# A change to a kernel

A Trainium2 kernel in Tile. Each change is traced through the code before it is run; then its result is given, and at the end why.

## The inputs

From the reference program:

~~~python
D_MODEL = 1024
BATCH = 1
SEQ = 256
DEPTH = 2
D_FF = 2816
EPS = 1e-6
NSA_HEADS = 8
NSA_KV_GROUPS = 2
HEAD_DIM = 64
NSA_WIDTH = NSA_HEADS * HEAD_DIM
KV_WIDTH = NSA_KV_GROUPS * HEAD_DIM
CMP_BLOCK = 32
CMP_STRIDE = 16
CMP_HIDDEN = 128
SLC_BLOCK = 64
RATIO = SLC_BLOCK // CMP_STRIDE
SLC_TOP_N = 16
WINDOW = 512
Q_BLOCK = 128
FORCE_BONUS = 1e4
CONV_WIDTH = 512
CONV_K = 3
IN_SIZES = (NSA_WIDTH, 3 * NSA_HEADS, KV_WIDTH, KV_WIDTH, KV_WIDTH, KV_WIDTH,
            KV_WIDTH, KV_WIDTH, CONV_WIDTH, CONV_WIDTH, CONV_WIDTH)
IN_COLS = sum(IN_SIZES)
IN_SPLITS = tuple(int(s) for s in np.cumsum(IN_SIZES)[:-1])
MIX_OUT = NSA_WIDTH + CONV_WIDTH
RWKV_HEAD = 64
RWKV_HEADS = D_MODEL // RWKV_HEAD
DECAY_LORA = 64
AAA_LORA = 64
GATE_LORA = 128
LNX_EPS = 64e-5
kernel_name = "hybrid_nsa_shortconv_rwkv7_macaron"
~~~

The reference program's inputs, by name, type and shape:

~~~text
x: float32 [1, 256, 1024]
l0_ffn1_pre_g: float32 [1024]
l0_ffn1_post_g: float32 [1024]
l0_ffn1_w_gate: float32 [1024, 2816]
l0_ffn1_w_up: float32 [1024, 2816]
l0_ffn1_w_down: float32 [2816, 1024]
l0_mix_pre_g: float32 [1024]
l0_mix_post_g: float32 [1024]
l0_w_in: float32 [1024, 2840]
l0_cmp_pe_k: float32 [32, 64]
l0_cmp_w1_k: float32 [2048, 128]
l0_cmp_w2_k: float32 [128, 64]
l0_cmp_pe_v: float32 [32, 64]
l0_cmp_w1_v: float32 [2048, 128]
l0_cmp_w2_v: float32 [128, 64]
l0_conv_w: float32 [3, 512]
l0_conv_b: float32 [512]
l0_w_out: float32 [1024, 1024]
l0_ffn2_pre_g: float32 [1024]
l0_ffn2_post_g: float32 [1024]
l0_ffn2_w_gate: float32 [1024, 2816]
l0_ffn2_w_up: float32 [1024, 2816]
l0_ffn2_w_down: float32 [2816, 1024]
l1_ffn1_pre_g: float32 [1024]
l1_ffn1_post_g: float32 [1024]
l1_ffn1_w_gate: float32 [1024, 2816]
l1_ffn1_w_up: float32 [1024, 2816]
l1_ffn1_w_down: float32 [2816, 1024]
l1_mix_pre_g: float32 [1024]
l1_mix_post_g: float32 [1024]
l1_mu: float32 [6, 1024]
l1_w_r: float32 [1024, 1024]
l1_w_k: float32 [1024, 1024]
l1_w_v: float32 [1024, 1024]
l1_w_o: float32 [1024, 1024]
l1_w0: float32 [1024]
l1_w_dec1: float32 [1024, 64]
l1_w_dec2: float32 [64, 1024]
l1_a0: float32 [1024]
l1_w_a1: float32 [1024, 64]
l1_w_a2: float32 [64, 1024]
l1_w_g1: float32 [1024, 128]
l1_w_g2: float32 [128, 1024]
l1_k_k: float32 [1024]
l1_k_a: float32 [1024]
l1_r_k: float32 [16, 64]
l1_lnx_g: float32 [1024]
l1_lnx_b: float32 [1024]
l1_ffn2_pre_g: float32 [1024]
l1_ffn2_post_g: float32 [1024]
l1_ffn2_w_gate: float32 [1024, 2816]
l1_ffn2_w_up: float32 [1024, 2816]
l1_ffn2_w_down: float32 [2816, 1024]
~~~

## The kernel

This version passes the check below. Parts that the changes do not touch are left out, as marked.

~~~python
from contextlib import ExitStack, contextmanager
from math import prod
import concourse.bass as bass
import concourse.tile as tile
from concourse import mybir
from concourse.masks import make_identity
F32 = mybir.dt.float32
F32R = mybir.dt.float32r
AF = mybir.ActivationFunctionType
ALU = mybir.AluOpType
AX = mybir.AxisListType.X
PSUM = bass.MemoryType.PSUM
P = 128
D = 1024
S = 256
KD = D // P
FF = 2816
KF = FF // P
EPS = 1e-6
KAPPA = 0.6065306597126334
def row_bcast(ap, n):
    return bass.AP(tensor=ap.tensor, offset=ap.offset, ap=[[0, P], [1, n]])
class Trunk:
    PIN = 15
    LAST = 4
    LEAD = (0, 4)
    SHQ = 2
    SH0 = 2
    PROJ = "fccfccccfcccmmfcmcfmmffcfcmfmfcmffcfffccmmmmffccc"
    ATT = "ffafaffafaffaaaafffaafffaafaaafaaafaafffaaafafafaffaffafffaafafafaafffaaafaaaafffffaffaafa"
    RE = 1
    VPIN = 5
    HSV = (0, 2, 3, 4, 7)
    HPIN = 1
    PRE = 14
    CA = 6
    CB = 11
    FILL = "vvvz-vvtvvvbvvvhth-vvvvtthvtvtvv-h-vv-h-"
    TAIL = ("vvvgvz0xxvxx0A00gAggsB0eA000aAy1a1y1a1aa1yBy11b1bb2B22b2B2b222ocpocc33cc33p3d/3dooddodqooo"
            "ooooooq")
    WIDE = (1, 3)
    MA = ()
    HP = ((1, 0),)
    def __init__(self, tc, A, es):
        self.tc, self.nc, self.A = tc, tc.nc, A
        pool = lambda name, bufs, **kw: es.enter_context(tc.tile_pool(name=name, bufs=bufs, **kw))
        self.const = pool("const", 1)
        self.nlo = 0
        self.lead = None
        self.raws = pool("raws", 4)
        self.up = pool("up", 18)
        self.bp = pool("bp", 8)
        self.xp = pool("xp", 4)
        self.small = pool("small", 1)
        self.gains = pool("gains", 2)
        self.ps_mm = pool("ps_mm", 4, space=PSUM)
        self.ps_fl = pool("ps_fl", 2, space=PSUM)
        self.ps_tr = pool("ps_tr", 2, space=PSUM)
        self.ident = self.const.tile([P, P], F32, name="ident")
        make_identity(self.nc, self.ident)
        self.nhalf = self.const.tile([P, 1], F32, name="nhalf")
        self.nc.vector.memset(self.nhalf, -0.5)
        self.x = [self.const.tile([P, D], F32, name=f"x{m}") for m in range(2)]
    def bank(self):
        return self.ps_mm.tile([P, 512], F32, name="mm")
    def fbank(self):
        return self.ps_fl.tile([P, 512], F32, name="fl")
    def tbank(self):
        return self.ps_tr.tile([P, 512], F32, name="tr")
    def u(self, dt=F32):
        return self.up.tile([P, 1024], dt, name="u")
    def b8(self, dt=F32):
        return self.bp.tile([P, 2048], dt, name="b8")
    def b8k(self, dt=F32):
        return self.b8(dt)[:, :2048].rearrange("p (k s) -> p k s", s=S)
    def xn(self):
        return self.xp.tile([P, 1024], F32, name="xn")
    def sm(self, name, *shape, bufs=1):
        return self.small.tile([P] + list(shape), F32, name=name, bufs=bufs)
    def behind(self, engine):
        traced = self.nc.cur_bb.bb.instructions
        return self.tc.issue_after(next(i for i in reversed(traced) if i.engine == engine))
    @contextmanager
    def pe_after(self, ins):
        traced = self.nc.cur_bb.bb.instructions
        n = len(traced)
        yield
        for i in traced[n:]:
            if i.engine == mybir.EngineType.PE:
                self.tc.add_manual_dep(i, ins.ins.name, mybir.DependencyInfo(
                    mybir.DependencyClass.Sync, mybir.DependencyReason.DATA))
    @contextmanager
    def pe_in_order(self):
        traced = self.nc.cur_bb.bb.instructions
        n = len(traced)
        yield
        prev = None
        for i in traced[n:]:
            if i.engine == mybir.EngineType.PE:
                if prev is not None:
                    self.tc.add_manual_dep(i, prev.name, mybir.DependencyInfo(
                        mybir.DependencyClass.NoSync, mybir.DependencyReason.DATA))
                prev = i
    def paced(self, main, fill):
        for ins in main:
            step = object()
            with self.pe_after(ins) if ins is not None else ExitStack():
                step = next(fill, step)
    def packed(self):
        t = self.small.tile([P, 1296], F32, name="pk")
        used = [0]
        def piece(*shape):
            o, n = used[0], prod(shape)
            used[0] += n
            assert used[0] <= 1296
            ap = t[:, o:o + n]
            return ap if len(shape) == 1 else ap.rearrange({2: "p (a b) -> p a b", 3: "p (a b c) -> p a b c"}[len(shape)],
                                                           **dict(zip("ab", shape)))
        return piece
    def load_x(self, m):
        for sl in self.HALF:
            self.nc.sync.dma_start(self.x[m][:, sl], self.A["x"][0, m * P:(m + 1) * P, sl])
    def store_x(self, m):
        if m < 0:
            return
        for sl in self.HALF:
            self.nc.sync.dma_start(self.A["out"][0, m * P:(m + 1) * P, sl], self.x[m][:, sl])
    def gain_cols(self, name):
        nc = self.nc
        row, col, pt = self.xn()[0:KD, 0:P], self.sm("gcol", KD), self.tbank()
        nc.sync.dma_start(row, self.A[name].rearrange("(k p) -> k p", p=P))
        nc.tensor.transpose(pt[:, :KD], row, self.ident[0:KD, 0:KD])
        nc.vector.tensor_copy(col, pt[:, :KD])
        return col
    def hl_tiles(self):
        return [self.b8(F32R).rearrange("p (k i s) -> p k i s", k=4, i=2) for _ in range(2)]
    def hl(self, t, k, s=slice(0, S)):
        return tuple(t[k // 4][:, k % 4, i, s] for i in range(2))
    def norm_in(self, gname):
        hilo = []
        def start(m, first=False):
            if m < 0:
                hilo.extend([(self.gain_cols if first else self.gain)(gname), *self.hl_tiles()])
                return
            g, *hl = hilo
            if g.shape[1] == KD:
                self.hT_split(self.pre_norm(m), hl, m, g)
            else:
                self.hT_split(self.pre_norm(m, g), hl, m)
        return hilo, start
    def gain(self, name):
        t = self.gains.tile([P, D], F32, name="gain")
        self.nc.sync.dma_start(t, row_bcast(self.A[name], D))
        return t
    def kview(self, name):
        return self.A[name].rearrange("(k p) f -> p k f", p=P)
    def split(self, src, hi, lo):
        self.nc.scalar.activation(hi, src, AF.Copy)
        return self.nc.vector.tensor_sub(lo, src, hi.bitcast(F32))
    def split_u(self, src):
        n = src.shape[1]
        hi, lo = (self.u(F32R)[:, :n * src.shape[2]].rearrange("p (a b) -> p a b", a=n) for _ in range(2))
        self.nlo += 1
        if n == 1 and src.shape[2] == 512:
            if self.nlo % 3 == 0:
                self.nc.vector.tensor_copy(hi, src)
                self.nc.gpsimd.tensor_sub(lo, src, hi.bitcast(F32))
            else:
                self.split(src, hi, lo)
            return hi, lo
        pool = self.share and self.nlo % self.share == 0
        self.nc.scalar.activation(hi, src, AF.Copy)
        ax = 1 if n > 1 else 2
        m = src.shape[ax] // (2 if pool else 1)
        for i in range(0, src.shape[ax], m):
            c = (slice(None),) * ax + (slice(i, i + m),)
            (self.nc.gpsimd if pool else self.nc.vector).tensor_sub(lo[c], src[c], hi[c].bitcast(F32))
        return hi, lo
    def load_w(self, src, nk, pieces, transfers=1):
        raw = self.raws.tile([P, nk, src.shape[2]], F32, name="raw")
        n = nk // transfers
        for i in range(0, nk, n):
            self.nc.sync.dma_start(raw[:, i:i + n, :], src[:, i:i + n, :])
        n = nk // pieces
        out = []
        for i in range(pieces):
            hi, lo = self.split_u(raw[:, i * n:(i + 1) * n, :])
            out += [(hi[:, k, :], lo[:, k, :]) for k in range(n)]
        return out
    def cols(self, src, spans):
        raw = self.raws.tile([P, KD, sum(w for _, w in spans)], F32, name="raw")
        o = 0
        for c, w in spans:
            self.nc.sync.dma_start(raw[:, :, o:o + w], src[:, :, c:c + w])
            o += w
        return raw
    def split_cols(self, raw, c0, n):
        nk = min(KD, 1024 // n)
        out = []
        for k0 in range(0, KD, nk):
            hi, lo = self.split_u(raw[:, k0:k0 + nk, c0:c0 + n])
            out += [(hi[:, k, :], lo[:, k, :]) for k in range(nk)]
        return out
    def mm3(self, out, a, b, start, stop):
        mm = self.nc.tensor.matmul
        mm(out, a[0], b[0], start=start, stop=False)
        mm(out, a[0], b[1], start=False, stop=False)
        mm(out, a[1], b[0], start=False, stop=stop)
    def rstd(self, ss, eps):
        nc = self.nc
        r, r2 = self.sm("rstd", 1, bufs=8), self.sm("rstd2", 1, bufs=8)
        nc.vector.scalar_tensor_tensor(r, ss[0], eps, ss[1], op0=ALU.add, op1=ALU.add)
        nc.gpsimd.tensor_tensor(r2, r, self.nhalf, op=ALU.pow)
        return r2
    HALF = (slice(0, 512), slice(512, 1024))
    def pre_norm(self, m, g=None):
        nc = self.nc
        xn, xg = self.xn(), self.x[m] if g is None else self.xn()
        ss = []
        for sl in self.HALF:
            ss.append(self.sm("ss", 1, bufs=8))
            nc.scalar.activation(xn[:, sl], self.x[m][:, sl], AF.Square, scale=1.0 / 32, accum_out=ss[-1])
            if g is not None:
                (nc.vector if m else nc.gpsimd).tensor_tensor(xg[:, sl], self.x[m][:, sl], g[:, sl], op=ALU.mult)
        r = self.rstd(ss, EPS)
        for sl in self.HALF:
            nc.vector.tensor_scalar(xn[:, sl], xg[:, sl], r, None, op0=ALU.mult)
        return xn
    def transposed(self, src, n):
        pt = self.tbank()
        for j in range(n):
            t = self.nc.tensor.transpose(pt[:, j * P:(j + 1) * P], src[:, j * P:(j + 1) * P], self.ident)
        self.last_tr = t.ins
        return pt[:, :n * P].rearrange("p (a b) -> p a b", b=P)
    def hT_split(self, xn, t, m, g=None):
        for h in range(2):
            pt = self.transposed(xn[:, h * 512:(h + 1) * 512], 4)
            hi, lo = (t[h][:, :, i, m * P:(m + 1) * P] for i in range(2))
            if g is None:
                self.split(pt, hi, lo)
                continue
            for i in range(4):
                k = h * 4 + i
                self.nc.scalar.activation(hi[:, i], pt[:, i, :], AF.Copy, scale=g[:, k:k + 1])
                self.nc.vector.scalar_tensor_tensor(lo[:, i], pt[:, i, :], g[:, k:k + 1], hi[:, i].bitcast(F32),
                                                    op0=ALU.mult, op1=ALU.subtract)
    def post_norm(self, m, g, half):
        nc = self.nc
        c = 0.5 if half else 1.0
        t, sq, ss = self.xn(), self.xn(), []
        def take(b):
            sl = self.HALF[len(ss)]
            ss.append(self.sm("ss", 1, bufs=8))
            nc.scalar.activation(sq[:, sl], b, AF.Square, scale=1.0 / (32 * c), accum_out=ss[-1])
            r = self.rstd(ss, EPS / (c * c)) if len(ss) == 2 else None
            nc.vector.tensor_mul(t[:, sl], b, g[:, sl])
            if r is not None:
                for sl in self.HALF:
                    nc.vector.scalar_tensor_tensor(self.x[m][:, sl], t[:, sl], r, self.x[m][:, sl],
                                                   op0=ALU.mult, op1=ALU.add)
        return take
    def out_proj(self, w, a, order, split, gname, half, after, by_k=False):
        ws = {}
        gpost = self.gain(gname)
        after(-1)
        yb = {}
        def fetch(i):
            if i < len(order) and order[i] not in ws:
                ws[order[i]], ws[order[i + 1]] = self.load_w(w(order[i]), 2, 2)
        def step(i, m, hh):
            k = order[i]
            fetch(i)
            b = ws[k][0][:, hh * 512:(hh + 1) * 512], ws[k][1][:, hh * 512:(hh + 1) * 512]
            if (m, hh) not in yb:
                yb[m, hh] = self.bank() if m else self.fbank()
            self.mm3(yb[m, hh], a(k, m), b, i == 0, i == len(order) - 1)
        for i in range(split):
            for m in range(2):
                for hh in range(2):
                    step(i, m, hh)
            yield
        tail = range(split, len(order))
        take = self.post_norm(0, gpost, half)
        steps = [(i, hh) for hh in range(2) for i in tail]
        if by_k:
            steps.sort()
            for i in (0, 2):
                fetch(i)
                yield
        for i, hh in steps:
            if by_k and i % 2 == 0:
                fetch(i + 4)
            step(i, 0, hh)
            if i == len(order) - 1:
                take(yb[0, hh])
            yield
        self.last_tr = None
        after(0)
        take = self.post_norm(1, gpost, half)
        n = len(order) - self.LAST
        steps = [(i, hh) for i in range(split, n) for hh in range(2)]
        steps += [(i, hh) for hh in range(2) for i in range(n, len(order))]
        with ExitStack() as es:
            for j, (i, hh) in enumerate(steps):
                if j == self.PIN and self.last_tr is not None:
                    es.enter_context(self.tc.issue_after(self.last_tr))
                step(i, 1, hh)
                if i == len(order) - 1 and hh == 0:
                    take(yb[1, 0])
                if j % 2:
# ... lines 311 to 314 left out
    def ffn(self, p):
        hilo, start = self.norm_in(p + "_pre_g")
        return start, lambda after: self.ffn_body(p, hilo[1:], after)
    def mm_wide(self, b, w, t):
        mm = self.nc.tensor.matmul
        for k in range(KD):
            x = t[k // 4][:, k % 4]
            b2 = b.rearrange("p (i s) -> p i s", i=2)
            if k < KD - 1:
                mm(b2, w[k][0], x, start=k == 0, stop=False)
                mm(b2[:, 0], w[k][1], x[:, 0], start=False, stop=False)
            else:
                mm(b2[:, 0], w[k][1], x[:, 0], start=False, stop=False)
                mm(b2, w[k][0], x, start=False, stop=True)
    def ffn_body(self, p, ht, after):
# ... lines 330 to 332 left out
        at = []
        def h(k, m):
            return self.hl(ht, k, slice(m * P, (m + 1) * P))
        def a(k, m):
            return tuple(t[:, k % 8, m * P:(m + 1) * P] for t in at[k // 8])
        at.append((self.b8k(F32R), self.b8k(F32R)))
        ws = [[], []]
        for j, src in enumerate((wg, wu)):
            for k in range(0, KD, 4):
                q = 4 if self.lead else 1
                ws[j] += self.load_w(src[:, k:k + 4, 0:512], 4, 2 * min(q, 2), q)
                if self.lead and (j, k) == self.LEAD:
                    self.lead()
                    self.lead = None
        for m in range(2):
# ... lines 348 to 353 left out
            nc.scalar.activation(sg, bg, AF.Silu)
            nc.vector.tensor_mul(aa, bu, sg)
            hi, lo = (t[:, 0:4, m * P:(m + 1) * P] for t in at[0])
            self.split(self.transposed(aa, 4), hi, lo)
        for kb in range(4, KF, 2):
            if kb % 8 == 0:
                at.append((self.b8k(F32R), self.b8k(F32R)))
            raws = [self.cols(src, [(kb * P, 2 * P)]) for src in (wg, wu)]
            t = self.xn()
            sg, aa = t[:, :512], t[:, 512:]
            for i in range(2):
                for raw, bank, dst in ((raws[0], self.fbank, sg), (raws[1], self.bank, aa)):
                    b, dst = bank(), dst[:, i * S:(i + 1) * S]
                    self.mm_wide(b, self.split_cols(raw, i * P, P), ht)
                    nc.scalar.activation(dst, b[:, S:], AF.Copy)
                    nc.vector.tensor_add(dst, b[:, :S], dst)
            nc.scalar.activation(sg, sg, AF.Silu)
            nc.vector.tensor_mul(aa, aa, sg)
            hi, lo = (t[:, kb % 8:kb % 8 + 2, :] for t in at[kb // 8])
            self.split(aa.rearrange("p (a b) -> p a b", b=S), hi, lo)
        for _ in self.out_proj(lambda k: wd[:, k:k + 2, :], a, list(range(KF)), 14, p + "_post_g", True, after):
            pass
    def l0_mix(self):
        hilo, start = self.norm_in("l0_mix_pre_g")
        return start, lambda after: self.l0_body(hilo[1:], after)
    def l0_body(self, ht, after):
        nc, A = self.nc, self.A
        self.share = self.SHQ
        V, T, G, SC = nc.vector, nc.tensor, nc.gpsimd, nc.scalar
        ident = self.ident
        H, NB = 8, 32
        BIG = 1e30
# ... lines 386 to 389 left out
        def h(k, m):
            return self.hl(ht, k, slice(m * P, (m + 1) * P))
        def hh(k):
            return self.hl(ht, k)
        def gather(b, pairs):
            for k, (x, y) in enumerate(pairs):
                self.mm3(b, x, y, k == 0, k == KD - 1)
                if k % 2 and k < KD - 1:
                    yield
        pk1 = self.b8()[:, :1536]
# ... lines 400 to 415 left out
        raw, vw = self.cols(win, [(920, P), (1176, P)]), []
        rawg = self.cols(win, [(512, 24)])
        for k0 in range(0, KD, 3):
            n = min(3, KD - k0)
            hi, lo = (self.u(F32R)[:, :n * 280].rearrange("p (a b) -> p a b", a=n) for _ in range(2))
            for src, c in ((raw, slice(0, 256)), (rawg, slice(256, 280))):
                self.split(src[:, k0:k0 + n, :], hi[:, :, c], lo[:, :, c])
            vw += [(hi[:, k, :], lo[:, k, :]) for k in range(n)]
        def queries(m):
            b = self.fbank()
            yield from gather(b, [(h(k, m), qw[k]) for k in range(KD)])
            q = self.xn()[:, :512]
            SC.activation(q.rearrange("p (r g d) -> p r g d", g=2, r=4), b.rearrange("p (g r d) -> p r g d", g=2, r=4),
                          AF.Copy, scale=0.125)
            yield
            t = (slice(None), slice(None), slice(m * P, (m + 1) * P))
            V.tensor_copy(qT[t], self.transposed(q, 4))
            SC.activation(qhl[0][t], qT[t], AF.Copy)
            G.tensor_sub(qhl[1][t], qT[t], qhl[0][t].bitcast(F32))
            yield
        def vals(m):
            b = self.fbank()
            yield from gather(b[:, :280], [(h(k, m), vw[k]) for k in range(KD)])
            SC.activation(val[m], b[:, :256].rearrange("p (a b) -> p a b", b=P), AF.Copy)
            e = pk(3, H)
            SC.activation(e, b[:, 256:280].rearrange("p (a b) -> p b a", b=3), AF.Copy)
            eg.append(e)
            yield
        def keys():
# ... lines 445 to 453 left out
            for e in eg:
                SC.activation(e, e, AF.Exp, scale=-1.0)
                G.tensor_scalar(e, e, 1.0, None, op0=ALU.add)
            yield
        def masks():
            bias.append(self.b8()[:, :2048].rearrange("p (h s) -> p h s", h=H))
            dm = self.xn()
            dist, madd = dm[:, 0:S], dm[:, S:2 * S]
            G.iota(dist, pattern=[[-1, S]], base=P, channel_multiplier=1, allow_small_or_imprecise_dtypes=True)
            V.tensor_scalar(madd, dist, 0.0, None, op0=ALU.is_ge)
            V.tensor_scalar(madd, madd, BIG, -BIG, op0=ALU.mult, op1=ALU.add)
            for i in range(H):
                V.scalar_tensor_tensor(bias[0][:, i, :], dist, -slopes[i], madd, op0=ALU.mult, op1=ALU.add)
                yield
            G.iota(cdist, pattern=[[P, 2], [-16, NB]], base=-31, channel_multiplier=1,
                   allow_small_or_imprecise_dtypes=True)
            V.tensor_scalar(cval, cdist, 0.0, None, op0=ALU.is_ge)
            V.tensor_scalar(cadd, cval, BIG, -BIG, op0=ALU.mult, op1=ALU.add)
            for i in range(H):
                V.scalar_tensor_tensor(cbias[:, :, i, :], cdist, -slopes[i], cadd, op0=ALU.mult, op1=ALU.add)
            yield
        def features():
            raw = self.cols(win, [(536, 256)])
            w = [self.split_cols(raw, i * P, P) for i in range(2)]
            for n in "kv":
                w1[n] = self.raws.tile([P, 16, P], F32, name="raw")
# ... lines 480 to 510 left out
        def compress():
            ga, hb = {}, {}
            for n in "kv":
                hb[n] = self.bank()
                for j in range(16):
                    T.matmul(hb[n][:, :33], w1[n][:, j, :], kd[n][:, j:j + 8 * 32 + 1:8], start=j == 0, stop=j == 15)
                    if j % 4 == 3 and j < 15:
                        yield
                pc = pk(1)
                V.tensor_copy(pc, hb[n][:, 32:33])
                t = pk(2, 2, 15)
                u, u2 = t[:, 0], t[:, 1]
                V.tensor_scalar(u, hb[n][:, :32].rearrange("p (a b) -> p a b", b=16)[:, :, :15], pc, None, op0=ALU.add)
                V.tensor_mul(u2, u, u)
                V.tensor_scalar(u2, u2, 0.044715, 1.0, op0=ALU.mult, op1=ALU.add)
                V.tensor_mul(u2, u2, u)
                SC.activation(u2, u2, AF.Tanh, scale=0.7978845608028654)
                ga[n] = pk(2, NB)
                G.memset(ga[n], 0.0)
                V.tensor_scalar(u2, u2, 1.0, 0.5, op0=ALU.add, op1=ALU.mult)
                V.tensor_mul(ga[n][:, :, :15], u2, u)
                yield
# ... lines 533 to 550 left out
        def combine(m, i, ob):
            V.tensor_mul(cf[m][:, i, :], sums[m][:, i, :], eg[m][:, i, :])
            V.reciprocal(cf[m][:, i, :], cf[m][:, i, :])
            first = oa[m] is None
            if first:
                oa[m] = self.u().rearrange("p (w h d) -> p w h d", w=2, d=64)
            dst = oa[m][:, 0 if first else 1]
            V.tensor_mul(dst, ob.rearrange("p (a b) -> p a b", b=64), cf[m][:, i, :, None].to_broadcast([P, H, 64]))
            if not first:
                V.tensor_add(oa[m][:, 0], oa[m][:, 0], dst)
        def attend(m):
            L = (m + 1) * P
# ... lines 563 to 565 left out
            else:
                todo = [[(br, h0 + r) for r in range(2) for br in range(2)] for h0 in range(0, H, 2)]
            nm = [self.sm("nm", H, bufs=4) for _ in range(2)]
            def scores(pieces):
                b = self.bank()
# ... lines 571 to 577 left out
                for i, (br, h) in enumerate(pieces):
                    V.tensor_tensor_reduce(s[:, i * L:(i + 1) * L], b[:, i * L:(i + 1) * L], bias[0][:, h, S - L:],
                                           1.0, -3.0e38, ALU.add, ALU.max, nm[br][:, h:h + 1])
                h0, h1 = pieces[0][1], pieces[-1][1] + 1
                for br in sorted({br for br, _ in pieces}):
                    V.tensor_scalar(nm[br][:, h0:h1], nm[br][:, h0:h1], -1.0, None, op0=ALU.mult)
                for i, (br, h) in enumerate(pieces):
                    SC.activation(s[:, i * L:(i + 1) * L], s[:, i * L:(i + 1) * L], AF.Exp, bias=nm[br][:, h:h + 1],
                                  accum_out=sums[m][:, 1 + br, h:h + 1])
                return s, pT
            def turn(s, pT):
                SC.activation(pT.rearrange("p (a b) -> p a b", b=P), self.transposed(s, 4), AF.Copy)
            def apply(pieces, pT):
                for i, (br, h) in enumerate(pieces):
                    if br not in o:
                        o[br] = self.bank()
                    g = h // 4
                    for c in range(m + 1):
                        j = i * (m + 1) + c
                        T.matmul(o[br][:, h * 64:(h + 1) * 64], pT[:, j * P:(j + 1) * P],
                                 val[c][:, br, g * 64:(g + 1) * 64], start=c == 0, stop=c == m)
                    if h + 1 == H:
                        combine(m, 1 + br, o[br])
            n, sp = len(todo), {}
            for i in range(n + 2):
                if i < n:
# ... lines 604 to 611 left out
        def attend_cmp(m):
# ... lines 613 to 617 left out
            for g in range(2):
                V.tensor_add(sc[:, g * 4:g * 4 + 4, :], b[:, :H * NB].rearrange("p (r g n) -> p g r n", g=2, n=NB)[:, g],
                             cbias[:, m, g * 4:g * 4 + 4, :])
            mx = self.sm("cmx", H, bufs=2)
            V.tensor_reduce(mx, sc, axis=AX, op=ALU.max)
            V.tensor_sub(sc, sc, mx[:, :, None].to_broadcast([P, H, NB]))
            SC.activation(sc, sc, AF.Exp)
            V.tensor_mul(sc, sc, cval[:, m:m + 1, :].to_broadcast([P, H, NB]))
            V.tensor_reduce(sums[m][:, 0, :], sc, axis=AX, op=ALU.add)
            V.tensor_scalar(sums[m][:, 0, :], sums[m][:, 0, :], 1e-30, None, op0=ALU.max)
            yield
# ... lines 629 to 638 left out
        def finish(m):
            s = (slice(None), slice(0, 4), slice(m * P, (m + 1) * P))
            self.split(self.transposed(oa[m][:, 0].rearrange("p a b -> p (a b)"), 4), mhi[s], mlo[s])
            yield
# ... lines 643 to 664 left out
        def a(k, m):
            return mhi[:, k, m * P:(m + 1) * P], mlo[:, k, m * P:(m + 1) * P]
        def seq(*gens):
            for g in gens:
                yield from g
        w1, w2, bias = {}, {}, []
# ... lines 671 to 691 left out
    def l1_mix(self):
        st = {}
        def start(m):
            if m < 0:
                self.l1_setup(st)
            else:
                self.l1_start(st, m)
        return start, lambda after: self.l1_body(st, after)
    def l1_setup(self, st):
        nc, A = self.nc, self.A
        V, T, G = nc.vector, nc.tensor, nc.gpsimd
# ... lines 703 to 717 left out
        lw1 = self.raws.tile([P, 2, KD, P], F32, name="raw")
# ... lines 719 to 726 left out
    def l1_mixin(self, st, out, i, k, t0, n):
        self.nc.vector.scalar_tensor_tensor(out, st["xx"][:, k, t0:t0 + n], st["cols"][:, k, i:i + 1],
                                            st["hT"][:, k, t0:t0 + n], op0=ALU.mult, op1=ALU.add)
    def l1_vraw(self, st, hh, i):
        raw = st["vraw"][hh, i] = self.raws.tile([P, 4, 512], F32, name="raw")
        self.nc.sync.dma_start(raw, self.kview("l1_w_v")[:, i * 4:i * 4 + 4, hh * 512:(hh + 1) * 512])
    def l1_start(self, st, m):
        V, SC = self.nc.vector, self.nc.scalar
# ... lines 735 to 739 left out
        xn = self.pre_norm(m, st["g"])
# ... lines 741 to 750 left out
    def l1_xv(self, st, m):
        for k in range(KD):
            self.l1_mixin(st, st["xv"][:, k, m * P:(m + 1) * P], 3, k, m * P, P)
    def l1_body(self, st, after):
# ... lines 755 to 757 left out
        V, T, G, SC = nc.vector, nc.tensor, nc.gpsimd, nc.scalar
        ident = self.ident
        NC, CH, C = 8, 4, 64
# ... lines 761 to 776 left out
        sel = self.small.tile([P, NC, 16], F32R, name="sel")
# ... lines 778 to 784 left out
        def lora_da(m):
            b = self.bank()[:, :P]
            s = slice(m * P, (m + 1) * P)
            for k in range(KD):
                T.matmul(b, st["da"][:, k, :], hT[:, k, s], start=k == 0, stop=False)
            for k in range(KD):
                T.matmul(b, st["mda"][:, k, :], xx[:, k, s], start=False, stop=k == KD - 1)
            SC.activation(hid[lo, s], b[lo], AF.Tanh)
            SC.activation(hid[hi, s], b[hi], AF.Copy)
        VT, ZV = [], []
        def values(hh, m):
            if len(VT) == hh:
                VT.append(self.gains.tile([P, 2, 512], F32, name="gain"))
            b = self.bank()
            for k in range(KD):
                if k % 4 == 0 and (hh, k // 4) not in st["vraw"]:
                    self.l1_vraw(st, hh, k // 4)
                T.matmul(b, st["xv"][:, k, m * P:(m + 1) * P], st["vraw"][hh, k // 4][:, k % 4, :],
                         start=k == 0, stop=k == KD - 1)
                yield
            b3, v3 = (t.rearrange("p (h d) -> p h d", d=64) for t in (b, VT[hh][:, m, :]))
            vm = vmean[:, m, hh * 8:hh * 8 + 8]
            z3 = lambda j: ZV[m][hi, j, hh * 8:hh * 8 + 8, :]
            bc = lambda j: vm[half[j], :, None].to_broadcast([64, 8, 64])
            if hh * m:
                SC.activation(VT[hh][:, m, :], b, AF.Copy)
                V.tensor_reduce(vm, b3, axis=AX, op=ALU.add)
                V.tensor_scalar(vm, vm, -1.0 / 64, None, op0=ALU.mult)
                for j in range(2):
                    V.tensor_add(z3(j), v3[half[j]], bc(j))
                yield
                return
            for h in range(8):
                SC.activation(v3[:, h], b3[:, h], AF.Copy, accum_out=vm[:, h:h + 1])
            SC.activation(vm, vm, AF.Copy, scale=-1.0 / 64)
            for j in range(2):
                if hh + m:
                    for h in range(8):
                        SC.activation(z3(j)[:, h], v3[half[j], h], AF.Identity, bias=vm[half[j], h:h + 1])
                else:
                    G.tensor_tensor(z3(j), v3[half[j]], bc(j), op=ALU.add)
            yield
        def run(*gens):
            for g in gens:
                for _ in g:
                    pass
        kr_ = [self.b8()[:, :2048].rearrange("p (c j s) -> p c j s", c=4, j=CH) for _ in range(2)]
        def zv_tile():
            ZV.append(self.b8()[:, :2048].rearrange("p (j h d) -> p j h d", j=2, h=16))
            G.memset(ZV[-1][lo], 0.0)
        zv_tile()
        BK = lambda c: gk[c // 4][:, c % 4]
        KR = lambda c: kr_[c // 4][:, c % 4]
# ... lines 838 to 846 left out
        raw = self.cols(wr, [(0, 2 * P)])
# ... lines 848 to 852 left out
        lw2 = self.raws.tile([P, 2, 1024], F32, name="raw")
# ... lines 854 to 857 left out
        def mixed(i):
            for hh in range(2):
                t = self.xn().rearrange("p (a b) -> p a b", b=S)
                for j in range(4):
                    self.l1_mixin(st, t[:, j, :], i, hh * 4 + j, 0, S)
                yield t
        def xsplit(i):
            out = []
            for t in mixed(i):
                h_, l_ = self.split_u(t)
                out += [(h_[:, j, :], l_[:, j, :]) for j in range(4)]
            return out
        def sblock(ws, x):
            b = self.bank()
            for k in range(KD):
                self.mm3(b[:, :S], ws[k], x[k], k == 0, k == KD - 1)
            return b[:, :S]
        xr = xsplit(0)
        xg = self.b8k()
# ... lines 877 to 892 left out
        for c in range(NC):
            b = sblock(rw.pop(c), xr)
            SC.activation(KR(c)[:, :, 64:128], m4(b), AF.Copy)
            for n in range(c + 1, min(c + 1 + self.RE, NC)):
                if n not in rw:
                    if n % 2 == 0:
                        raw = self.cols(wr, [(n * P, 2 * P)])
                    rw[n] = self.split_cols(raw, (n % 2) * P, P)
            with self.behind(mybir.EngineType.DVE):
                next(mx_, None)
                if c > 3:
# ... lines 904 to 909 left out
        dt = self.gains.tile([P, 1024], F32, name="gain")
        dt4 = dt.rearrange("p (t j h) -> p t j h", j=2, h=16)
        AM = []
        def kstep(c, kw):
# ... lines 914 to 920 left out
            for ps, dst, o in ((lo, cz4[:, :, 1:], W0), (hi, m4(ta), A0)):
                b = self.fbank()
                T.matmul(b[:, :S], lw2[ps, 0, cs], hid[ps, :], start=True, stop=True)
                SC.activation(dst, m4(b[:, :S]), AF.Tanh, scale=0.5, bias=col(o))
            G.memset(cz4[:, :, 0:1], 0.0)
            G.tensor_scalar(cz4[:, :, 1:], cz4[:, :, 1:], 0.5, 0.5, op0=ALU.mult, op1=ALU.add)
            V.tensor_tensor_scan(cz, rst, cz, 0.0, ALU.mult, ALU.add)
            SC.activation(m4(ep), cz4[:, :, 1:], AF.Exp, scale=KAPPA)
            SC.activation(cz, cz, AF.Exp, scale=-KAPPA)
            G.tensor_scalar(ff[:, c, :], cz4[:, :, 64], 1.0, None, op0=ALU.mult)
            G.tensor_scalar(ku, ta, col(KA), col(KB), op0=ALU.mult, op1=ALU.add)
            V.scalar_tensor_tensor(ta, ta, 1.0, ep, op0=ALU.add, op1=ALU.mult)
            b = sblock(kw, xk)
            SC.activation(kr, b, AF.Copy, scale=col(KK))
            SC.activation(sp[:, :S], b, AF.Square, scale=col(KK))
            V.tensor_mul(ku, b, ku)
            kap, r = KR(c)[:, :, 0:64], KR(c)[:, :, 64:128]
# ... lines 938 to 944 left out
        def head_sums(c):
            for i in range(2):
                t = T.matmul(hs[0:16, :], sel[:, c, :], hsp[:, c % 2, i], start=c + i == 0, stop=c + i == NC)
            return t.ins
        def head_split(c, sp):
            for o in (0, S):
                h_, l_ = (hsp[:, c % 2, i, o:o + S] for i in range(2))
                SC.activation(h_, sp[:, o:o + S], AF.Copy)
                (V if c in self.HSV else G).tensor_sub(l_, sp[:, o:o + S], h_.bitcast(F32))
        def gram(c):
            t = self.u().rearrange("p (q j s) -> p q j s", q=2, j=CH)
            AM.append(t)
            b = [self.bank().rearrange("p (j s) -> p j s", j=CH) for _ in range(2)]
            for j in range(CH):
# ... lines 959 to 962 left out
            for g in range(2):
                for h_ in range(2):
                    s = slice(h_ * 32, h_ * 32 + 32)
                    d = slice(g * 64 + h_ * 32, g * 64 + h_ * 32 + 32)
                    for q in range(2):
                        src = t[s, q, 2 * g:2 * g + 2, s].rearrange("p j t -> p t j")
                        dst = dt4[d, :, :, 2 * c + q]
                        if q:
                            SC.activation(dst, src, AF.Copy)
                        else:
                            V.tensor_copy(dst, src)
        for c in range(NC):
            if c % 2 == 0:
# ... lines 976 to 996 left out
        def bonus():
            SC.activation(t16[0:16, S:], hs[0:16, S:], AF.Copy)
            for g in range(2):
                SC.activation(rn[lo, 2 * g:2 * g + 2, :], rnc[half[g]].rearrange("p (j h) -> p j h", j=2), AF.Copy)
            b = self.bank()
            for m in range(2):
                T.transpose(b[:, m * 16:m * 16 + 16], t16[0:16, S + m * P:S + (m + 1) * P], ident[0:16, 0:16])
            SC.activation(bon, b[:, 0:32].rearrange("p (m h) -> p m h", m=2), AF.Copy)
            yield
        XT, X1 = [], []
        def base():
            li, xi = self.xn(), self.xn()
            SC.activation(xi, ones.to_broadcast([P, 1024]), AF.Copy, scale=0.0)
            V.memset(xi[:, 0:1024:33], 1.0)
            V.transpose(li, dt)
# ... lines 1012 to 1018 left out
            for j in range(31):
# ... lines 1020 to 1024 left out
                for e, _, row, col, t in act:
                    e.tensor_tensor(t, col, row, op=ALU.mult)
                ins = [e.tensor_tensor(x, x, t, op=ALU.subtract) for e, x, _, _, t in act]
                yield ins[0]
            xt, xs = self.u(), self.u()
            V.transpose(xs.rearrange("p (j h) -> p j h", h=32), xi.rearrange("p (i j) -> p j i", j=32))
# ... lines 1031 to 1034 left out
        def spread(g):
            xs, xt = xc
            x1 = xs
            if g:
                x1 = self.xn()
                SC.activation(x1[0:32, :], xs[64:96, :], AF.Copy)
            X1.append(x1[0:32, :].rearrange("p (j h) -> p h j", h=32))
            SC.activation(XT[g][0:32, :, 0:32], xt[g * 64:g * 64 + 32], AF.Copy)
            return V.tensor_copy(XT[g][32:64, :, 32:64], xt[g * 64 + 32:g * 64 + 64])
        def x64(g):
            mid = slice(32, 64)
            tt = self.xn()[mid].rearrange("p (j h s) -> p j h s", j=2, s=32)
            for j in range(2):
                b = self.tbank()[mid].rearrange("p (h s) -> p h s", s=32)
                for h in range(16):
                    T.matmul(b[:, h, :], AM[h // 2][0:32, h % 2, 2 * g + j, 32:64], X1[g][:, j * 16 + h, :],
                             start=True, stop=True)
                ins = V.tensor_mul(tt[:, j], b, rn[mid, 2 * g + j, :, None].to_broadcast([32, 16, 32]))
                yield ins
            for j in range(2):
                b = self.tbank()[0:32].rearrange("p (h s) -> p h s", s=32)
# ... lines 1056 to 1058 left out
                if g:
                    SC.activation(dst, b, AF.Copy, scale=-1.0)
                else:
                    V.tensor_scalar(dst, b, -1.0, None, op0=ALU.mult)
                yield
        tok = []
        def tokens():
            for j in range(CH - 1):
                t = self.u().rearrange("p (c d) -> p c d", c=NC)
                tok.append(t)
                for hf in range(2):
                    b = self.tbank().rearrange("p (c d) -> p c d", c=4)
                    for i in range(4):
                        T.transpose(b[:, i, :], BK(hf * 4 + i)[:, j, :], ident)
                    SC.activation(t[:, hf * 4:hf * 4 + 4, :], b, AF.Copy)
                    yield
        LG, QG, lnx = {}, {}, []
        def gate_in():
            b = self.bank()[:, :S]
            for k in range(KD):
                T.matmul(b, g1[:, k, :], xg[:, k, :], start=k == 0, stop=k == KD - 1)
                if k % 2:
                    yield
            SC.activation(hg, b, AF.Tanh, scale=0.5)
            G.tensor_scalar(hg, hg, 0.5, 0.5, op0=ALU.mult, op1=ALU.add)
            yield
        def gates():
            for m in range(2):
                LG[m] = self.u()
                for hh in range(2):
                    b = self.fbank()
                    sl = slice(hh * 512, (hh + 1) * 512)
                    T.matmul(b, hg[:, m * P:(m + 1) * P], wg2[:, sl], start=True, stop=True)
                    if hh:
                        SC.activation(LG[m][:, sl], b, AF.Copy)
                    else:
                        V.tensor_copy(LG[m][:, sl], b)
                    yield
        def affine(m):
            if not lnx:
                lnx.append(self.raws.tile([P, 2, 1024], F32, name="raw"))
# ... lines 1100 to 1103 left out
            for hh in range(2):
                sl = slice(hh * 512, (hh + 1) * 512)
                G.tensor_tensor(qg[:, sl].rearrange("p (h d) -> p h d", d=64),
                                VT[hh][:, m, :].rearrange("p (h d) -> p h d", d=64),
                                bon[:, m, hh * 8:hh * 8 + 8, None].to_broadcast([P, 8, 64]), op=ALU.mult)
                G.tensor_tensor(qg[:, sl], qg[:, sl], lnx[0][:, 1, sl], op=ALU.add)
                yield
                G.tensor_tensor(qg[:, sl], qg[:, sl], lg[:, sl], op=ALU.mult)
                G.tensor_tensor(lg[:, sl], lg[:, sl], lnx[0][:, 0, sl], op=ALU.mult)
                yield
        state = self.u().rearrange("p (q c i) -> p q c i", q=2, c=NC)
        for q in range(2):
            G.memset(state[half[1 - q], q], 0.0)
        YB = {}
        def chain(j):
# ... lines 1119 to 1129 left out
            for h in range(2):
                for c in range(4 * h, 4 * h + 4):
                    for q in range(2):
                        T.matmul(kb[h][lo, c % 4, q, :], AM[c][:, q, j, 0:64], zv(c, q),
                                 start=not j and c % 4 + q == 0, stop=c % 4 + q == 4)
                V.scalar_tensor_tensor(u4[lo, ch[h]], kb[h][lo], -1.0,
                                       rn[lo, j, hd[h], None].to_broadcast([64, 8, 64]).rearrange("p (c q) i -> p c q i", q=2),
# ... lines 1137 to 1165 left out
            for h in range(2):
                for c in range(4 * h, 4 * h + 4):
                    for q in range(2):
                        T.matmul(kb[h][hi, c % 4, q, :], AM[c][:, q, j, 64:128], zv(c, q),
                                 start=not j and c % 4 + q == 0, stop=c % 4 + q == 4)
                yield
        mx, ys = [], {}
        def chunk_norm(j):
            m, jj = j // 2, j % 2
            if m not in ys:
                ys[m] = self.xn()
            var, rs = self.sm("var", 16, bufs=2), self.sm("rs", 16, bufs=2)
            for h in range(2):
                if j in self.WIDE:
                    y2 = ys[m][hi, h * 512:h * 512 + 512]
                    SC.activation(y2.rearrange("p (c q i) -> p c q i", c=4, q=2), YB[j][h][hi], AF.Square, scale=0.125)
                    V.tensor_reduce(var[hi, h * 8:h * 8 + 8], y2.rearrange("p (n i) -> p n i", i=64), axis=AX, op=ALU.add)
                    yield
                    continue
                for n in range(8):
                    SC.activation(ys[m][hi, n * 64:n * 64 + 64], YB[j][h][hi, n // 2, n % 2, :], AF.Square, scale=0.125,
                                  accum_out=var[hi, h * 8 + n:h * 8 + n + 1])
                yield
            v, r, t = var[hi], rs[hi], self.sm("root", 16, bufs=2)[hi]
            V.tensor_scalar(v, v, 64e-5, None, op0=ALU.add)
            SC.activation(t, v, AF.Sqrt)
            V.reciprocal(r, t)
            V.tensor_mul(t, r, r)
            V.scalar_tensor_tensor(t, t, -0.5, v, op0=ALU.mult, op1=ALU.mult)
            V.scalar_tensor_tensor(r, t, 1.5, r, op0=ALU.add, op1=ALU.mult)
            yield
            for h in range(2):
                hd = slice(8 * h, 8 * h + 8)
                if (j, h) in self.MA:
                    for n in range(8):
                        SC.activation(ys[m][half[jj], h * 512 + n * 64:h * 512 + n * 64 + 64], YB[j][h][hi, n // 2, n % 2, :],
                                      AF.Copy, scale=rs[hi, h * 8 + n:h * 8 + n + 1])
                    yield
                    continue
# ... lines 1205 to 1208 left out
        def head_out(m):
            y = ys[m]
            for h in range(2):
                sl = slice(h * 512, h * 512 + 512)
                e = G if (m, h) in self.HP else V
                e.tensor_tensor(y[:, sl], y[:, sl], LG[m][:, sl], op=ALU.mult)
                e.tensor_tensor(y[:, sl], y[:, sl], QG[m][:, sl], op=ALU.add)
            yield
            self.hT_split(y, mx, m)
            yield
        def seq(*gens):
            for g in gens:
                yield from g
        def a(k, m):
            return self.hl(mx, k, slice(m * P, (m + 1) * P))
        def zeros():
            for _ in range(2):
                XT.append(self.b8()[:, :2048].rearrange("p (h t) -> p h t", t=64))
                SC.activation(XT[-1][32:64, :, 0:32], ones[32:64, :, None].to_broadcast([32, 32, 32]), AF.Copy, scale=0.0)
                yield
        parts = dict(b=bonus(), t=tokens(), v=seq(values(0, 1), values(1, 0), values(1, 1)), h=gate_in(), z=zeros(), g=gates())
        def fill():
            for p in self.FILL:
                if p in parts:
                    next(parts[p])
                yield
        fill = fill()
        for i in range(self.PRE):
            with self.tc.issue_after(last_hs) if i >= self.HPIN else ExitStack():
                next(fill)
        self.paced(base(), fill)
        run(fill)
        self.share = 1
        def late(g, first=0):
            E = mybir.EngineType
            for _ in range(first):
                next(g)
                yield
            for _ in iter(int, 1):
                with self.behind(E.DVE), self.behind(E.Activation), self.behind(E.Pool):
                    if next(g, g) is g:
                        return
                yield
        def spread1():
            spread(1)
            SC.activation(self.sm("root", 16, bufs=2)[:, 0:1], ones, AF.Sqrt)
            yield
        mx.extend(self.hl_tiles())
        out = self.out_proj(lambda k: wo[:, k:k + 2, :], a, list(range(KD)), 0, "l1_mix_post_g", False, after, True)
        parts |= {str(j): chain(j) for j in range(CH)}
        parts |= {"abcd"[j]: late(chunk_norm(j), 2) for j in range(CH)}
        parts |= dict(x=x64(0), y=x64(1), s=late(spread1()), e=late(parts["v"]), p=late(head_out(0)), q=head_out(1),
                      A=late(affine(0)), B=late(affine(1)), o=late(out))
        with self.pe_in_order():
            for p in self.TAIL:
                if p == "/":
                    self.share = 2
                elif p != " ":
                    next(parts[p])
        for n, g in parts.items():
            assert n in "o" or next(g, None) is None, n
        run(out)
def build(tc, A, stages):
    with ExitStack() as es:
        t = Trunk(tc, A, es)
        parts = [getattr(t, s[0])(*s[1:]) for s in stages]
        start = parts[0][0]
        t.load_x(0)
        start(-1, True)
        start(0)
        def lead():
            t.load_x(1)
            start(1)
        t.lead = lead
        for i, (_, body) in enumerate(parts):
            body(parts[i + 1][0] if i + 1 < len(parts) else t.store_x)
_INS = ['x', 'l0_ffn1_pre_g', 'l0_ffn1_post_g', 'l0_ffn1_w_gate', 'l0_ffn1_w_up', 'l0_ffn1_w_down', 'l0_mix_pre_g', 'l0_mix_post_g', 'l0_w_in', 'l0_cmp_pe_k', 'l0_cmp_w1_k', 'l0_cmp_w2_k', 'l0_cmp_pe_v', 'l0_cmp_w1_v', 'l0_cmp_w2_v', 'l0_conv_w', 'l0_conv_b', 'l0_w_out', 'l0_ffn2_pre_g', 'l0_ffn2_post_g', 'l0_ffn2_w_gate', 'l0_ffn2_w_up', 'l0_ffn2_w_down', 'l1_ffn1_pre_g', 'l1_ffn1_post_g', 'l1_ffn1_w_gate', 'l1_ffn1_w_up', 'l1_ffn1_w_down', 'l1_mix_pre_g', 'l1_mix_post_g', 'l1_mu', 'l1_w_r', 'l1_w_k', 'l1_w_v', 'l1_w_o', 'l1_w0', 'l1_w_dec1', 'l1_w_dec2', 'l1_a0', 'l1_w_a1', 'l1_w_a2', 'l1_w_g1', 'l1_w_g2', 'l1_k_k', 'l1_k_a', 'l1_r_k', 'l1_lnx_g', 'l1_lnx_b', 'l1_ffn2_pre_g', 'l1_ffn2_post_g', 'l1_ffn2_w_gate', 'l1_ffn2_w_up', 'l1_ffn2_w_down']
_STAGES = [("ffn", "l0_ffn1"), ("l0_mix",), ("ffn", "l0_ffn2"),
           ("ffn", "l1_ffn1"), ("l1_mix",), ("ffn", "l1_ffn2")]
def kernel(**inputs):
    import numpy as _np
    import concourse.bacc as _bacc
    from concourse.bass_utils import run_bass_kernel_spmd as _run
    nc = _bacc.Bacc("TRN2", target_bir_lowering=False, num_devices=1)
    arrays, aps = {}, {}
    for name in _INS:
        a = _np.ascontiguousarray(inputs[name])
        arrays[f"in_{name}_dram"] = a
        aps[name] = nc.dram_tensor(f"in_{name}_dram", a.shape, mybir.dt.from_np(a.dtype), kind="ExternalInput").ap()
    aps["out"] = nc.dram_tensor("out_0_dram", (1, S, D), F32, kind="ExternalOutput").ap()
    with tile.TileContext(nc, schedule_with_timeline_sim=True) as tc:
        build(tc, aps, _STAGES)
    r = _run(nc, [arrays], core_ids=[0])
    return r.results[0]["out_0_dram"]
~~~

## The check

Each version is built for the chip and then run in the instruction-level simulator with its race detector on. The run must end, and the outputs must be finite and agree with the reference within bounds. A version can fail by a data race, a semaphore race, a deadlock, NaN or inf, wrong values, a read of memory that it has not written, or a refusal by the build. The simulator fills memory that was never written with NaN and refuses most reads of bytes that still belong to an earlier tile. Tile gives a tile its slot at its first write; tiles of one tag take their slots in the order in which the code first writes them, while other ready work may be reordered; a deadlock over slots is found when the kernel is built. The race detector takes semaphore waits and drains, with what follows from them, as order. Queue order serves between TensorE's matmuls and transposes, except in the row-tile case below; on another engine it does not order a compute instruction's write after an earlier compute instruction's read, whatever the distance. It also counts as data races, when nothing orders them, two engines on one PSUM bank and 32-partition quadrant, reads included; two matmuls from different row tiles of one tiling mode into one bank and quadrant; and two Pool instructions in which different Q7 cores both read or both write the same 16 partitions, the cores being counted from each operand's start partition. A wait on an engine's compute instruction covers its earlier compute instructions. Most reads of SBUF or PSUM bytes last written under another tensor's name are refused, padding included.

## Change 1, to the kernel above

~~~diff
--- before.py
+++ after.py
@@ -60,6 +60,11 @@
         make_identity(self.nc, self.ident)
         self.nhalf = self.const.tile([P, 1], F32, name="nhalf")
         self.nc.vector.memset(self.nhalf, -0.5)
+        self.epsc = {}
+        for e in (EPS, EPS / (0.5 * 0.5)):
+            self.epsc[e] = self.const.tile([P, 1], F32, name="eps")
+            self.nc.vector.memset(self.epsc[e], e)
+        self.tail_of, self.held, self.free = {}, [], 0
         self.x = [self.const.tile([P, D], F32, name=f"x{m}") for m in range(2)]
     def bank(self):
         return self.ps_mm.tile([P, 512], F32, name="mm")
@@ -158,6 +163,12 @@
         self.nc.scalar.activation(hi, src, AF.Copy)
         return self.nc.vector.tensor_sub(lo, src, hi.bitcast(F32))
     def split_u(self, src):
+        self.free -= 1
+        with ExitStack() as es:
+            for i in self.held if self.free < 0 else ():
+                es.enter_context(self.tc.issue_after(i))
+            return self.split_free(src)
+    def split_free(self, src):
         n = src.shape[1]
         hi, lo = (self.u(F32R)[:, :n * src.shape[2]].rearrange("p (a b) -> p a b", a=n) for _ in range(2))
         self.nlo += 1
@@ -206,23 +217,33 @@
         mm(out, a[0], b[0], start=start, stop=False)
         mm(out, a[0], b[1], start=False, stop=False)
         mm(out, a[1], b[0], start=False, stop=stop)
-    def rstd(self, ss, eps):
+    def rstd(self, ss):
         nc = self.nc
         r, r2 = self.sm("rstd", 1, bufs=8), self.sm("rstd2", 1, bufs=8)
-        nc.vector.scalar_tensor_tensor(r, ss[0], eps, ss[1], op0=ALU.add, op1=ALU.add)
-        nc.gpsimd.tensor_tensor(r2, r, self.nhalf, op=ALU.pow)
+        nc.scalar.activation(r, ss[1], AF.Identity, bias=ss[0])
+        self.tail_of["pow"] = nc.gpsimd.tensor_tensor(r2, r, self.nhalf, op=ALU.pow).ins
         return r2
+    def sum_in(self, ss, sq, src, scale, eps):
+        s = self.sm("ss", 1, bufs=8)
+        i = self.nc.scalar.activation(sq, src, AF.Square, scale=scale, accum_out=s)
+        if not ss:
+            e = self.sm("sse", 1, bufs=8)
+            self.nc.vector.tensor_scalar(e, s, eps, None, op0=ALU.add)
+            s = e
+        ss.append(s)
+        return i
     HALF = (slice(0, 512), slice(512, 1024))
     def pre_norm(self, m, g=None):
         nc = self.nc
         xn, xg = self.xn(), self.x[m] if g is None else self.xn()
         ss = []
         for sl in self.HALF:
-            ss.append(self.sm("ss", 1, bufs=8))
-            nc.scalar.activation(xn[:, sl], self.x[m][:, sl], AF.Square, scale=1.0 / 32, accum_out=ss[-1])
+            self.tail_of["sq"] = self.sum_in(ss, xn[:, sl], self.x[m][:, sl], 1.0 / 32, EPS).ins
             if g is not None:
-                (nc.vector if m else nc.gpsimd).tensor_tensor(xg[:, sl], self.x[m][:, sl], g[:, sl], op=ALU.mult)
-        r = self.rstd(ss, EPS)
+                self.tail_of["xg"] = nc.vector.tensor_tensor(xg[:, sl], self.x[m][:, sl], g[:, sl], op=ALU.mult).ins
+        r = self.rstd(ss)
+        if m == 0 and g is not None:
+            self.held, self.free = list(self.tail_of.values()), 4
         for sl in self.HALF:
             nc.vector.tensor_scalar(xn[:, sl], xg[:, sl], r, None, op0=ALU.mult)
         return xn
@@ -250,9 +271,8 @@
         t, sq, ss = self.xn(), self.xn(), []
         def take(b):
             sl = self.HALF[len(ss)]
-            ss.append(self.sm("ss", 1, bufs=8))
-            nc.scalar.activation(sq[:, sl], b, AF.Square, scale=1.0 / (32 * c), accum_out=ss[-1])
-            r = self.rstd(ss, EPS / (c * c)) if len(ss) == 2 else None
+            self.sum_in(ss, sq[:, sl], b, 1.0 / (32 * c), EPS / (c * c))
+            r = self.rstd(ss) if len(ss) == 2 else None
             nc.vector.tensor_mul(t[:, sl], b, g[:, sl])
             if r is not None:
                 for sl in self.HALF:
~~~

### Trace

1. The diff, hunk by hunk.
- Hunk 1: two `const` tiles `[P, 1]` named `"eps"`, each memset on VectorE; new state `tail_of`, `held`, `free`.
- Hunk 2: `split_u` counts `free` down and wraps the old body (`split_free`) in `issue_after` for each entry of `held`.
- Hunk 3: `rstd` replaces the VectorE add by a ScalarE `Identity` with bias and records the `pow`; `sum_in` adds tag `"sse"` (bufs 8); `pre_norm` moves the `m == 0` multiply into `xg` from GpSimd to VectorE and sets `held`.
- Hunk 4: `post_norm` calls `sum_in` and the new `rstd`.

2. Hunk 1, slots. The pool is `self.const = pool("const", 1)`, one slot per tag. The keys are 1e-6 and 1e-6 / 0.25 = 4e-6, two distinct values, so the loop makes two tiles. Both carry `name="eps"`. The passing code shows that the name is the tag: `bank()` makes every tile as `name="mm"` and rotates them through four slots, and the two `x` tiles, which must live together, get distinct names `f"x{m}"`. So tile A (1e-6) and tile B (4e-6) share the single slot of tag `"eps"`.

3. Does B wait for ever on A's slot? A takes the slot at its memset. Tile releases a tile after all of its accessors. A search of the diff for `epsc` finds it only in hunk 1: `sum_in` passes `eps` as an immediate in `tensor_scalar(e, s, eps, None, op0=ALU.add)`, and `rstd` takes its bias from `ss[0]`. The left-out lines are unchanged and come from a version without `epsc`, so they cannot read it. A's only accessor is its memset; its release follows that instruction, and B's memset then takes the slot. The wait is memset A, release A, memset B, with nothing leading back. Had a later norm read A, B's memset would have waited on a reader far down the VectorE stream; no such reader exists.

4. The two memsets write the same four bytes per partition from one engine. B's write depends on A's release, which is the same slot handover every rotating tag uses, and Tile emits the wait for it. Nobody reads those bytes under either name, so no stale read arises.

5. Hunk 3, arithmetic. Old: `r = (ss[0] + eps) + ss[1]`. New, first half: `ss` is empty, so `e = s0 + eps` and `ss = [e]`. Second half: `ss` is not empty, so `ss = [e, s1]`. Then `activation(r, ss[1], AF.Identity, bias=ss[0])` gives `s1 + (s0 + eps)`. The Trainium skill, "ScalarE: Activation LUTs", states that the engine computes `func(scale * in + bias)` with scale and bias as one fp32 fused multiply-add, that the bias may be a per-partition `[128,1]` operand, and that identity is in every table set. The sum matches the old one to rounding. The page warns of a function missing from the active set; a function held in every set is not exposed to that.

6. Hunk 4, constants. `half=True`: `c = 0.5`, scale 1/16, eps 4e-6, the value passed before to `rstd`. `half=False`: scale 1/32, eps 1e-6. `sl = self.HALF[len(ss)]` is still taken before the append, so trip 1 uses columns 0:512 and trip 2 uses 512:1024. `len(ss) == 2` holds only after the second `sum_in`, since each call appends once.

7. New neighbours on ScalarE. The `Identity` reads `s1`, which the `Square` directly before it wrote through `accum_out`. Is a same-engine read safe? The Trainium skill, "VectorE: DVE Perf Modes", warns that such a read is stale without a semaphore, for a ScalarE accumulator output as well. Both accesses name the same `"ss"` tile and are traced outside any critical section, so Tile records the read-after-write and places the wait. The bias `e` comes from VectorE, and the `pow` on GpSimd now reads `r` from ScalarE; both are tracked tile dependencies.

8. Tags `"ss"` and `"sse"`. Per norm: two `"ss"` tiles and one `"sse"`, each written before its single read. In `out_proj`, `take(yb[0, 0])` writes `e`, which lives until the `Identity` in `take(yb[0, 1])`. At most three norms are close together (post 0, pre 0, post 1): six `"ss"` and three `"sse"` against eight slots each. Growth is nine tiny slots, so no space sum is formed.

9. `xg` on VectorE. It reads `x[m][:, sl]` and `g[:, sl]`, both SBUF from partition 0, so the two inputs start in one quadrant. ScalarE reads `x[m]` at the same time, which is two reads of SBUF. `take` touches PSUM as before: `Square` reads `b`, then `tensor_mul` reads `b`, and Tile serializes that same-bank pair.

10. Hunk 2, first trips. `held = []`, `free = 0`. The first call is `start(-1, True)`, then `start(0)` with `g.shape[1] == KD`, so `pre_norm(0)` has `g is None` and `held` stays empty. Through `l0_ffn1`, `free` goes -1, -2 and onward, with the loop running over an empty list. The expression parses as `self.held if self.free < 0 else ()`.

11. Middle trip. In `l0_ffn1`'s `out_proj`, `after(0)` runs `pre_norm(0, g)`: `held` is the second `Square` (ScalarE), the `pow` (GpSimd) and the second `xg` multiply (VectorE); `free = 4`. The next four `split_u` calls see 3, 2, 1, 0 and are free. From the fifth on, each ScalarE copy gets an edge to the `Square`, each VectorE op to the multiply, each GpSimd subtract to the `pow`. `.ins` is the form that `self.last_tr = t.ins` already gives to `issue_after`, and `late` already nests three such contexts.

12. Can these edges close a cycle? Each points from a later-traced instruction to an earlier-traced one. The held instructions need `x[0]` from post-norm 0, the gain, and `xn`, `ss`, `sse`, `rstd` and `rstd2` slots. All `w_down` weights were split before that: with `split = 14`, the tail steps for `m = 0` fetch up to k = 21 before `after(0)`. In `l1_mix`, `by_k` fetches 0 and 2 first, then 4 and 6 at `i = 0, 2`, also before `after(0)`. The slots they need are released by earlier-traced readers. A delayed split takes its `"u"` slots later and holds nothing that the norm wants.

13. Last trip. `l1_mix`'s `after(0)` sets `held` for `l1_ffn2`; the final `after` is `store_x`, which has no norm, and no split follows. `l1_start` calls `pre_norm(m, st["g"])`; its surrounding lines, and those of `ffn_body`, `out_proj` and `l1_setup`, are left out and are not judged. No wait is removed by the diff: the dropped VectorE add and GpSimd multiply have replacements on the same tiles.

14. Weighing. The values are unchanged, all new operands are legal, and the ordering edges point backward in trace order. The riskiest new access is the second `self.nc.vector.memset(self.epsc[e], e)` on a one-slot tag; it is closed by `tensor_scalar(e, s, eps, None, op0=ALU.add)`, which uses an immediate and leaves tile A without readers. Second in risk is a slot deadlock at build from the altered schedule, for which no cycle was found. The forecast is a pass.

Verdict before the run: it passes the check (chance of passing: 82 in 100).

### Result

The version passed the check. It also gave the right result on a Trainium2 chip.

## Why change 1 passed

A near version deadlocked:

~~~text
DeadlockException: Deadlock detected!
Tile eps_94 (needed by I-95, InstMemset from kernel.py::66) is waiting for a slot of tag 'eps' (without tag= or offset=, a tile's tag is its name) of pool 'const' (bufs=1); all of that tag's slots are held by eps_92.
Tile gain_3014 (needed by I-3015, InstDMACopy from kernel.py::158) is waiting for a slot of tag 'gain' (without tag= or offset=, a tile's tag is its name) of pool 'gains' (bufs=2); all of that tag's slots are held by gain_1299, gain_1301.
[cut]
~~~

From that version to this one:

~~~diff
--- before.py
+++ after.py
@@ -229,5 +229,5 @@
         if not ss:
             e = self.sm("sse", 1, bufs=8)
-            self.nc.scalar.activation(e, s, AF.Identity, bias=self.epsc[eps])
+            self.nc.vector.tensor_scalar(e, s, eps, None, op0=ALU.add)
             s = e
         ss.append(s)
@@ -244,5 +244,5 @@
         r = self.rstd(ss)
         if m == 0 and g is not None:
-            self.held = []
+            self.held, self.free = list(self.tail_of.values()), 4
         for sl in self.HALF:
             nc.vector.tensor_scalar(xn[:, sl], xg[:, sl], r, None, op0=ALU.mult)
@@ -1318,5 +1318,5 @@
     aps["out"] = nc.dram_tensor("out_0_dram", (1, S, D), F32, kind="ExternalOutput").ap()
     with tile.TileContext(nc, schedule_with_timeline_sim=True) as tc:
-        build(tc, aps, _STAGES[:5])
+        build(tc, aps, _STAGES)
     r = _run(nc, [arrays], core_ids=[0])
     return r.results[0]["out_0_dram"]
~~~

The weak point is the loop that makes two tiles with `self.const.tile([P, 1], F32, name="eps")` in `pool("const", 1)`. The rule comes from the near version's message: without `tag=` or `offset=`, a tile's tag is its name, so both tiles share one slot. The second memset needs the first tile's slot, which Tile releases only after every accessor of that tile.

The line that keeps this version right is `self.nc.vector.tensor_scalar(e, s, eps, None, op0=ALU.add)`. With `eps` as an immediate, nothing reads `epsc`. The first tile is released after its own memset.

The near version had `self.nc.scalar.activation(e, s, AF.Identity, bias=self.epsc[eps])`. There every `pre_norm` reads the 1e-6 tile, up to the last norm of the kernel, while the `half=True` post-norm of `l0_ffn1` reads the 4e-6 tile and writes the `x` that later norms need. The cycle: the second memset waits for the last reader of the first tile, which waits on `x`, which waits on the second tile. The message shows it: eps_94, needed by I-95, a memset, waits for the slot held by eps_92. The wait of gain_3014 is likely a consequence, its holders' readers being stuck behind the same cycle. A version with that one line alone swapped is not run. The deadlock arose at build, so no program reached a chip.

The trace in hindsight. The forecast was right. Step 3 decided it: `epsc` has no reader, and it named the failure a reader would bring, which the near version's message confirms, along with step 2's reading of name as tag. Step 11 is incomplete: `held` is also set by `after(0)` of `l0_mix` and of both middle feed-forward stages. Step 8 undercounts with "at most three norms": the next stage's pre-norm for `m = 1` must follow post 1 (its call is in the left-out end of `out_proj`), which makes four norms, eight `"ss"` and four `"sse"` tiles, still within eight slots each. Step 12 assumed slot releases in left-out lines of `ffn_body`, `out_proj` and `l1_setup`; step 11 rested on `.ins` by analogy with `last_tr`. The pass settles both, and step 14's doubt about a slot deadlock from the `issue_after` edges.

To carry over. When a change creates tiles in a loop under one `name=` in a `bufs=1` pool, list every accessor of each tile. Where their tag has one slot, the later tile's first write waits for the earlier tile's last accessor, so the build deadlocks if that accessor depends on the later tile.
